# A change to a kernel

A Trainium2 kernel in Tile. Each change is traced through the code before it is run; then its result is given, and at the end why.

## The inputs

From the reference program:

~~~python
D_MODEL = 1024
BATCH = 1
SEQ = 256
DEPTH = 2
BLOCK = 128
EPS = 1e-6
ML_HEADS = 4
ML_HEAD_DIM = 128
ML_WIDTH = ML_HEADS * ML_HEAD_DIM
ML_CONV = 4
SG_GROUPS = 4
SG_GROUP_DIM = 128
SG_WIDTH = SG_GROUPS * SG_GROUP_DIM
FOX_HEADS = 4
FOX_HEAD_DIM = 128
FOX_WIDTH = FOX_HEADS * FOX_HEAD_DIM
DIFF_HEADS = 4
DIFF_QK_DIM = 64
DIFF_V_DIM = 128
DIFF_WIDTH = DIFF_HEADS * DIFF_V_DIM
ROPE_THETA = 500000.0
ROPE_DIMS = DIFF_QK_DIM // 4
D_FF = 2816
N_EXPERTS = 8
TOP_K = 2
D_FF_EXPERT = 3584
EVEN_SPLITS = (ML_WIDTH, ML_WIDTH, ML_WIDTH, ML_WIDTH, 2 * ML_HEADS, SG_WIDTH, SG_WIDTH)
ODD_SPLITS = (FOX_WIDTH, FOX_WIDTH, FOX_WIDTH, FOX_HEADS,
              DIFF_HEADS * 2 * DIFF_QK_DIM, DIFF_HEADS * 2 * DIFF_QK_DIM, DIFF_WIDTH)
EVEN_PROJ = sum(EVEN_SPLITS)
ODD_PROJ = sum(ODD_SPLITS)
kernel_name = "hybrid_mlstm_gmlp_fox_diff_moe"
~~~

The reference program's inputs, by name, type and shape:

~~~text
x: float32 [1, 256, 1024]
even_norm_mix: float32 [1, 1024]
even_w_in: float32 [1, 1024, 3080]
even_ml_conv_w: float32 [1, 4, 1024]
even_ml_conv_b: float32 [1, 1024]
even_ml_gate_b: float32 [1, 2, 4]
even_ml_norm_g: float32 [1, 512]
even_sg_norm_g: float32 [1, 512]
even_sg_w: float32 [1, 4, 128, 128]
even_sg_b: float32 [1, 4, 128]
even_w_out: float32 [1, 1024, 1024]
even_norm_ffn: float32 [1, 1024]
ffn_w_gate_up: float32 [1, 1024, 5632]
ffn_w_down: float32 [1, 2816, 1024]
odd_norm_mix: float32 [1, 1024]
odd_w_in: float32 [1, 1024, 3076]
odd_fox_f_b: float32 [1, 4]
odd_diff_lambda: float32 [1, 4, 64]
odd_diff_norm_g: float32 [1, 128]
odd_w_out: float32 [1, 1024, 1024]
odd_norm_ffn: float32 [1, 1024]
moe_w_router: float32 [1, 1024, 8]
moe_w_gate_up: float32 [1, 8, 1024, 7168]
moe_w_down: float32 [1, 8, 3584, 1024]
final_norm: float32 [1024]
~~~

## The kernel

This version passes the check below. Parts that the changes do not touch are left out, as marked.

~~~python
import math
from contextlib import ExitStack, contextmanager, nullcontext
import numpy as np
import concourse.bass as bass
import concourse.tile as tile
from concourse import mybir
from concourse._compat import with_exitstack
import concourse._compat as _compat
def _warn_once_fixed(msg, *args, **kwargs):
    kwargs.pop("level", None)
    pass
_compat.warn_once_per_call_stack = _warn_once_fixed
_compat.log.warn_once_per_call_stack = _warn_once_fixed
try:
    import concourse.bass as _b
    _b.log.warn_once_per_call_stack = _warn_once_fixed
except Exception:
    pass
F32 = mybir.dt.float32
F32R = mybir.dt.float32r
BF16 = mybir.dt.bfloat16
I32 = mybir.dt.int32
AF = mybir.ActivationFunctionType
OP = mybir.AluOpType
AX = mybir.AxisListType
PSUM = bass.MemoryType.PSUM
D = 1024
S = 256
H = 4
EPS = 1e-6
DFF = 2816
NE = 8
DFE = 3584
NJ = DFE // 512
CAP = 128
NEG = -1.0e30
HL_BUFS = 6
RAW_BUFS = 16
SPARE = 2
SLOTS = (6, 6, 6)
LOOKAHEAD = 2
BA = 1
N1, N2, N3, HALF = 0, 1, 1, 1
LAMBDA_INIT = 0.8 - 0.6 * math.exp(-0.3 * 1)
C_NORM = 0
C_CONVW = 32
C_CONVB = 64
C_SGB = 72
C_MLG = 76
C_DNG = 80
C_GI = 81
C_GF = 82
C_FF = 83
C_COS = 84
C_SIN = 100
N_CONST = 116
@with_exitstack
def body(ctx: ExitStack, tc: tile.TileContext, x_in, cst_in, lam_in, sgg_in, sgw_in, eg_in, fg_in, wr_in, fin_in,
         ew_s, ew_t, ew_o, ff_gu, ff_d, ow_s, ow_t, ow_o, moe_gu, moe_d, out):
    nc = tc.nc
    PE, ACT, DVE, POOL, SP = nc.tensor, nc.scalar, nc.vector, nc.gpsimd, nc.sync
    const = ctx.enter_context(tc.tile_pool(name="const", bufs=1))
    main = ctx.enter_context(tc.tile_pool(name="main", bufs=1))
    hl_p = ctx.enter_context(tc.tile_pool(name="hl", bufs=HL_BUFS))
    raw_p = ctx.enter_context(tc.tile_pool(name="raw", bufs=1))
    pre_stack = ctx.enter_context(ExitStack())
    pre = pre_stack.enter_context(tc.tile_pool(name="pre", bufs=1, side="right"))
    ring = [(raw_p, f"raw{i}") for i in range(RAW_BUFS)]
    spare = [ring.pop() for _ in range(SPARE)]
    def more_slots(n):
        p = ctx.enter_context(tc.tile_pool(name=f"raw_{len(ring)}", bufs=1, reuse_waits="tile"))
        ring.extend((p, f"raw{len(ring)}") for _ in range(n))
    def take(shape, dt, keep=False):
        p, name = slot = ring.pop(0)
        if not keep:
            ring.append(slot)
        r = p.tile(shape, dt, name=name)
        return (r, slot) if keep else r
    def load(src):
        r, slot = take([128, 1024], F32, keep=True)
        SP.dma_start(r if len(src.shape) == 2 else r.rearrange("p (k n) -> p k n", k=2), src)
        return r, slot
    def load_block(src):
        return [load(src[:, HS[h]]) for h in range(2)]
    def split(half, cuts=1):
        r, slot = half
        hi = hl_p.tile([128, 1024], F32R, name="whi")
        p, name = spare[0]
        lo = p.tile([128, 1024], F32R, name=name)
        ring.append(spare.pop(0))
        spare.append(slot)
        n = 1024 // cuts
        for i in range(0, 1024, n):
            done = (ACT.activation(hi[:, i:i + n], r[:, i:i + n], AF.Copy),
                    DVE.tensor_sub(lo[:, i:i + n], r[:, i:i + n], hi[:, i:i + n].bitcast(F32)))
        return hi, lo, done
    def split_cols(srcs):
        halves = [[load(src.rearrange("p (k n) -> p k n", k=2)[:, :, NS[n]]) for src in srcs] for n in range(2)]
        tiles = []
        for half in halves:
            tiles.append([])
            for raw in half:
                hi, lo, _ = split(raw)
                tiles[-1] += [(hi[:, NS[k]], lo[:, NS[k]]) for k in range(2)]
        return tiles
    def split_block(src, k, after=None, loaded=None, cuts=1, log=None):
        if k == 0:
            return split_cols(src)
        tiles = []
        for h, raw in enumerate(loaded or load_block(src)):
            with behind(*(after[h] if after else ())):
                hi, lo, done = split(raw, cuts)
            if log is not None and h == HALF:
                log.append(done)
            n = 2048 // k
            for i in range(k // 2):
                tiles.append((hi[:, i * n:(i + 1) * n], lo[:, i * n:(i + 1) * n]))
        return tiles
    def mm3(o, a, b, first, last):
        PE.matmul(o, a[0], b[0], start=first, stop=False)
        PE.matmul(o, a[0], b[1], start=False, stop=False)
        return PE.matmul(o, a[1], b[0], start=False, stop=last)
    def transpose(o, i, n=128):
        return PE.transpose(o, i, ident[:n, :n])
    def cols(pair, k, sl):
        return pair[0][:, k, sl], pair[1][:, k, sl]
    TS = (slice(0, 128), slice(128, 256))
    NS = (slice(0, 512), slice(512, 1024))
    HS = (slice(0, 1024), slice(1024, 2048))
    cst = const.tile([128, N_CONST], F32, name="cst")
    ACT.dma_start(cst, cst_in)
    x_sb, x_slots = zip(*(take([128, D], F32, keep=True) for _ in range(2)))
    w0 = []
    for n in range(2):
        for t in range(2):
            SP.dma_start(x_sb[t][:, NS[n]], x_in[:, t, NS[n]])
        w0.append(load(ew_s[0][:, HS[n]]))
    egr = pre.tile([128, 8, 8], F32, name="egr")
    ACT.dma_start(egr, eg_in)
    ident = const.tile([128, 128], F32, name="ident")
    POOL.memset(ident, 0.0)
    POOL.affine_select(ident, ident, pattern=[[-1, 128]], base=0, channel_multiplier=1,
                       compare_op=OP.not_equal, fill=1.0)
    ones = const.tile([128, 128], F32, name="ones")
    DVE.memset(ones, 1.0)
    mhalf = const.tile([128, 8], F32, name="mhalf")
    DVE.memset(mhalf, -0.5)
    wr = const.tile([128, 8, 8], F32, name="wr")
    ACT.dma_start(wr, wr_in)
    DVE.tensor_mul(wr, wr, cst[:, C_NORM + 24:C_NORM + 32, None].to_broadcast([128, 8, 8]))
    low = const.tile([128, 8, 8], F32, name="low")
    POOL.affine_select(low, ones[:, None, :8].to_broadcast([128, 8, 8]), pattern=[[1, 8], [-1, 8]],
                       base=0, channel_multiplier=0, compare_op=OP.is_gt, fill=0.0)
    tri = const.tile([128, 128], F32, name="tri")
    POOL.affine_select(tri, ones, pattern=[[1, 128]], base=0, channel_multiplier=-1, compare_op=OP.is_gt, fill=0.0)
    sel = pre.tile([4, 4, 128], F32, name="sel")
    POOL.affine_select(sel, ones[:4, None, :128].to_broadcast([4, 4, 128]), pattern=[[-1, 4], [0, 128]], base=0,
                       channel_multiplier=1, compare_op=OP.is_equal, fill=0.0)
    def junk(n, pool=pre):
        return pool.tile([128, 512], BF16, name="junk")[:, :n]
    def rms_scale(pool, ss, n, name, w, gain=1.0):
        ms = pool.tile([128, w], F32, name=name + "_ms")
        DVE.tensor_scalar(ms, ss, 1.0 / n, EPS, op0=OP.mult, op1=OP.add)
        r = pool.tile([128, w], F32, name=name + "_r")
        POOL.tensor_tensor(r, ms, mhalf[:, :w], op=OP.pow)
        if gain != 1.0:
            r2 = pool.tile([128, w], F32, name=name + "_r2")
            DVE.tensor_scalar(r2, r, gain, None, op0=OP.mult)
            return r2
        return r
    def scale_split(p, g, dst, k0, t):
        f = pre.tile([128, 4, 128], F32, name="ssplit", bufs=2)
        scaled = DVE.tensor_mul(f, p, g[:, :, None].to_broadcast([128, 4, 128]))
        hi, lo = (d[:, k0:k0 + 4, TS[t]] for d in dst)
        return scaled, ACT.activation(hi, f, AF.Copy), DVE.tensor_sub(lo, f, hi.bitcast(F32))
    @contextmanager
    def behind(*instructions):
        with ExitStack() as st:
            for i in instructions:
                st.enter_context(tc.issue_after(i.ins))
            yield
    class Norm:
        def __init__(self, psum, idx):
            self.psum, self.idx, self.n = psum, idx, 0
            self.hT = (main.tile([128, 8, 256], F32R, name="hTh"), main.tile([128, 8, 256], F32R, name="hTl"))
            self.ss = pre.tile([128, 2, 2], F32, name="nss", bufs=2)
        def half(self, t, n, added=None, mm=None):
            self.added, self.n = added, self.n + 1
            if self.n < 4:
                self.turn(t, n)
        def turn(self, t, n):
            xs = x_sb[t][:, NS[n]]
            p = self.psum.tile([128, 4, 128], F32, name="wk")
            for k in range(4):
                transpose(p[:, k], xs[:, k * 128:(k + 1) * 128])
            c0 = C_NORM + 8 * self.idx + 4 * n
            self.last = scale_split(p, cst[:, c0:c0 + 4], self.hT, 4 * n, t)
            if (t, n) != (1, 0):
                self.square(t, n)
        def square(self, t, n):
            with behind(self.last[1]):
                ACT.activation(junk(512), x_sb[t][:, NS[n]], AF.Square, accum_out=self.ss[:, n, t:t + 1])
        def finish(self, *mm):
            with behind(*mm):
                self.turn(1, 1)
            self.square(1, 0)
            with behind(*self.last):
                self.scales()
        def scales(self):
            s = pre.tile([128, 2], F32, name="nsum", bufs=2)
            DVE.tensor_add(s, self.ss[:, 0], self.ss[:, 1])
            self.r = rms_scale(pre, s, D, "n", 2)
        def bcast(self, tag="wk"):
            p = self.psum.tile([128, 256], F32, name=tag)
            for t in range(2):
                PE.matmul(p[:, TS[t]], self.r[:, t:t + 1].to_broadcast([128, 128]), ident, start=True, stop=True)
            self.rb = pre.tile([128, 256], F32, name="rb")
            ACT.activation(self.rb, p, AF.Copy)
    def split_T(psum, y, dst, k0, t, scale=None):
        p = psum.tile([128, 4, 128], F32, name="wk")
        for k in range(4):
            transpose(p[:, k], y[:, k * 128:(k + 1) * 128])
        ts = TS[t]
        if scale is None:
            ACT.activation(dst[0][:, k0:k0 + 4, ts], p, AF.Copy)
            DVE.tensor_sub(dst[1][:, k0:k0 + 4, ts], p, dst[0][:, k0:k0 + 4, ts].bitcast(F32))
        else:
            scale_split(p, scale, dst, k0, t)
    def proj_tok(hT, src0, src1, psum, t_outer=False):
        acc = [psum.tile([128, 512], F32, name="acc") for _ in range(2)]
        w = []
        for kg, src in enumerate((src0, src1)):
# ... lines 233 to 242 left out
    def proj_chan(hT, src, psum, tag="acc", mid=None, **kw):
        acc = [psum.tile([128, 256], F32, name=tag) for _ in range(2)]
        w = split_block(src, 8, **kw)
        for h in range(2):
            for c in range(2):
                for k in range(4 * h, 4 * h + 4):
                    i = mm3(acc[c], (w[k][0][:, TS[c]], w[k][1][:, TS[c]]), (hT[0][:, k], hT[1][:, k]), k == 0, k == 7)
                    if mid and h == c == 0 and k == 1:
                        mid(i)
        return acc
    def gate_weights(pool, raw, width, groups):
        hi, lo = (pool.tile([128, 8, width], F32R, name=n) for n in ("gwh", "gwl"))
        POOL.memset(hi.bitcast(F32), 0.0)
        POOL.memset(lo.bitcast(F32), 0.0)
        for a, b, n in groups:
            ACT.activation(hi[:, :, b:b + n], raw[:, :, a:a + n], AF.Copy)
            DVE.tensor_sub(lo[:, :, b:b + n], raw[:, :, a:a + n], hi[:, :, b:b + n].bitcast(F32))
        return hi, lo
    def gate_proj(gw, hT, psum, mid=None):
        g = psum.tile([gw[0].shape[2], 256], F32, name="wk")
        for k in range(8):
            i = mm3(g, (gw[0][:, k], gw[1][:, k]), (hT[0][:, k], hT[1][:, k]), k == 0, k == 7)
            if mid and k == 3:
                mid(i)
        return g
    def log_sigmoid(pool, z, bias, n):
        az = pool.tile([n, 256], F32, name="lsa")
        ACT.activation(az, z, AF.Abs, bias=bias)
        ACT.activation(az, az, AF.Exp, scale=-1.0)
        ACT.activation(az, az, AF.Ln, bias=1.0)
        lf = pool.tile([n, 256], F32, name="lsf")
        DVE.tensor_scalar(lf, z, bias, 0.0, op0=OP.add, op1=OP.min)
        DVE.tensor_sub(lf, lf, az)
        return lf
    def x_add(acc, t, n):
        xs = x_sb[t][:, NS[n]]
        return DVE.tensor_add(xs, acc, xs)
    def out_proj(yT, src, psum, done):
        acc = [[psum.tile([128, 512], F32, name="acc") for _ in range(2)] for _ in range(2)]
# ... lines 282 to 292 left out
    def even_mixer(psum, pool, nm):
        hT = nm.hT
        qk = []
        for i in range(4):
# ... lines 297 to 302 left out
            zr = pool.tile([128, 2, 256], F32, name="zr", bufs=2)
            cv = pool.tile([128, 2, 256], F32, name="cv", bufs=2)
# ... lines 305 to 313 left out
            o = pool.tile([128, 2, 256], F32, name=f"qk{i}")
# ... lines 315 to 320 left out
        gf = pool.tile([4, 256], F32, name="gf")
        DVE.tensor_mul(gf, gp[32:36], nm.rb[32:36])
        li = pool.tile([4, 256], F32, name="li")
# ... lines 324 to 326 left out
        b_r = pool.tile([4, 256], F32, name="b_r")
        a_r = pool.tile([4, 256], F32, name="a_r")
        M_r = pool.tile([4, 256], F32, name="M_r")
        nM_r = pool.tile([4, 256], F32, name="nM_r")
        fl_r = pool.tile([4, 256], F32, name="fl_r")
        wi_r = pool.tile([4, 128], F32, name="wi_r")
        m1 = pool.tile([4, 1], F32, name="m1")
# ... lines 334 to 343 left out
        va = [pool.tile([128, 4, 129], F32, name=f"va{t}") for t in range(2)]
# ... lines 345 to 349 left out
        cp = psum.tile([128, 2, 3, 4], F32, name="wk")
# ... lines 351 to 354 left out
        col = pool.tile([128, 2, 3, 4], F32, name="col")
        DVE.tensor_copy(col, cp)
        wq = pool.tile([128, 4], F32, name="wq")
        DVE.tensor_scalar(wq, col[:, 1, 2], 128.0 ** -0.5, None, op0=OP.mult)
        wT = []
        for c in range(2):
            mp = psum.tile([128, 4, 128], F32, name="wk")
            for h in range(4):
                PE.matmul(mp[:, h], sel[:, h], nM_r[:, TS[c]], start=True, stop=True)
            we = pool.tile([128, 4, 128], F32, name=f"we{c}")
# ... lines 365 to 369 left out
        kp = psum.tile([128, 4, 128], F32, name="wk")
        for h in range(4):
            transpose(kp[:, h], kT(h)[:, 0:128])
        wk_ = pool.tile([128, 4, 128], F32, name="wk_")
        DVE.tensor_mul(wk_, kp, wT[0][:, :, 127:128].to_broadcast([128, 4, 128]))
        CT = pool.tile([128, 4, 129], F32, name="CT")
        for hh in range(2):
            c_ps = psum.tile([128, 2, 129], F32, name="wk")
# ... lines 378 to 381 left out
        for c in range(2):
            cs = TS[c]
            sp = psum.tile([128, 4, 128], F32, name="wk")
            for h in range(4):
                PE.matmul(sp[:, h], kT(h)[:, cs], qT(h)[:, cs], start=True, stop=True)
            pT = pool.tile([128, 4, 128], F32, name="pT")
            DVE.scalar_tensor_tensor(pT, sp, 128.0 ** -0.5, wT[c], op0=OP.mult, op1=OP.mult)
            nd = pool.tile([128, 4, 129], F32, name="nd")
            for hh in range(2):
                n_ps = psum.tile([128, 2, 129], F32, name="wk")
# ... lines 392 to 396 left out
                else:
                    i_ps = psum.tile([128, 2, 129], F32, name="wk")
                    for h in range(2):
                        PE.matmul(i_ps[:, h], qT(2 * hh + h)[:, cs], CT[:, 2 * hh + h], start=True, stop=True)
                    it = pool.tile([128, 2, 129], F32, name="it")
# ... lines 402 to 404 left out
            den = pool.tile([128, 4], F32, name="den")
# ... lines 406 to 408 left out
            rden = pool.tile([128, 4], F32, name="rden")
            DVE.reciprocal(rden, den)
            hn = pool.tile([128, 4, 128], F32, name="hn", bufs=2)
            DVE.tensor_mul(hn, nd[:, :, 0:128], rden[:, :, None].to_broadcast([128, 4, 128]))
            ss = pool.tile([128, 4], F32, name="mss")
# ... lines 414 to 417 left out
        sgm = pool.tile([128, 4, 128], F32, name="sgm")
        SP.dma_start(sgm, sgw_in)
        POOL.affine_select(sgm, sgm, pattern=[[0, 4], [1, 128]], base=0, channel_multiplier=-1,
                           compare_op=OP.is_ge, fill=0.0)
        sgg = pool.tile([128, 512], F32, name="sgg")
# ... lines 423 to 425 left out
        for t in range(2):
            vs = pool.tile([128, 512], F32, name="t512", bufs=4)
            ACT.activation(vs, acc[t], AF.Gelu_apprx_tanh, scale=nm.r[:, t:t + 1])
            ss = pool.tile([128, 1], F32, name="vss", bufs=2)
            ACT.activation(junk(512), vs, AF.Square, accum_out=ss)
            r = rms_scale(pool, ss, 512, "v", 1)
            vn = pool.tile([128, 512], F32, name="t512", bufs=4)
            DVE.scalar_tensor_tensor(vn, vs, r, sgg, op0=OP.mult, op1=OP.mult)
            mp = psum.tile([128, 4, 128], F32, name="wk")
            for g in range(4):
                PE.matmul(mp[:, g], sgm[:, g], vn[:, g * 128:(g + 1) * 128], start=True, stop=True)
            mx = pool.tile([128, 4, 128], F32, name=f"mx{t}")
# ... lines 438 to 440 left out
        yT = (main.tile([128, 8, 256], F32R, name="yTh"), main.tile([128, 8, 256], F32R, name="yTl"))
        acc = proj_tok(hT, ew_t[4], ew_t[5], psum)
        for t in range(2):
            so = pool.tile([128, 512], F32, name="t512", bufs=4)
            ACT.activation(so, acc[t], AF.Sigmoid, scale=nm.r[:, t:t + 1])
            y = pool.tile([128, 512], F32, name="t512", bufs=4)
# ... lines 447 to 452 left out
        for t in range(2):
            u = pool.tile([128, 512], F32, name="t512", bufs=4)
            ACT.activation(u, acc[t], AF.Gelu_apprx_tanh, scale=nm.r[:, t:t + 1])
            y = pool.tile([128, 512], F32, name="t512", bufs=4)
# ... lines 457 to 459 left out
    def ffn(psum, pool, nm, done):
        hT = nm.hT
        acc = None
        NP = DFF // 256
        acts = {}
        def up(p):
            a = (pool.tile([128, 2, 256], F32R, name="ah", bufs=3), pool.tile([128, 2, 256], F32R, name="al", bufs=3))
# ... lines 467 to 471 left out
            for i in range(2):
                g, u = gu.pop(0) if gu else proj_chan(hT, ff_gu[2 * p + i], psum, "wk")
                gs = pool.tile([128, 256], F32, name="gs", bufs=2)
                DVE.tensor_mul(gs, g, nm.rb)
                sg = pool.tile([128, 256], F32, name="sg", bufs=2)
                ACT.activation(sg, gs, AF.Silu)
                at = pool.tile([128, 256], F32, name="at", bufs=2)
# ... lines 479 to 483 left out
        def down(p):
            w = split_block(ff_d[p], 2)
            a = acts.pop(p)
            for k in range(2):
                for t in range(2):
                    for n in range(2):
                        mm3(acc[t][n], cols(a, k, TS[t]), (w[k][0][:, NS[n]], w[k][1][:, NS[n]]),
                            p == 0 and k == 0, False)
        def last_downs(ps):
            w, a = [], []
            for p in ps:
                w += split_block(ff_d[p], 2)
                a += [cols(acts[p], k, slice(0, 256)) for k in range(2)]
            for t in range(2):
                for n in range(2):
                    for k in range(len(w)):
                        mm3(acc[t][n], (a[k][0][:, TS[t]], a[k][1][:, TS[t]]), (w[k][0][:, NS[n]], w[k][1][:, NS[n]]),
                            False, k == len(w) - 1)
                    done(t, n, x_add(acc[t][n], t, n))
        for p in range(NP):
            up(p)
            if p == 1:
                acc = [[psum.tile([128, 512], F32, name="acc") for _ in range(2)] for _ in range(2)]
# ... lines 507 to 509 left out
    def odd_mixer(psum, nm, release):
        hT = nm.hT
        stack = [ExitStack() for _ in range(3)]
        late, mid, pool = (st.enter_context(tc.tile_pool(name=n, bufs=1, side="right"))
                           for st, n in zip(stack, ("odd_late", "odd_mid", "odd_early")))
        fgr = pool.tile([128, 8, 4], F32, name="fgr")
        SP.dma_start(fgr, fg_in)
        lam4 = pool.tile([128, 4, 64], F32, name="lam4")
        SP.dma_start(lam4, lam_in.to_broadcast([128, 256]).rearrange("p (a b) -> p a b", a=4))
        gw = gate_weights(pool, fgr, 32, ((0, 0, 4),))
        after = [(nm.last[1], nm.added)]
# ... lines 521 to 523 left out
        for i in range(4):
# ... lines 525 to 528 left out
            o = pool.tile([128, 2, 256], F32, name=f"fqk{i}")
# ... lines 530 to 533 left out
        fz = pool.tile([4, 256], F32, name="fz")
        DVE.tensor_mul(fz, gp[0:4], nm.rb[0:4])
        lf = log_sigmoid(pool, fz, cst[0:4, C_FF:C_FF + 1], 4)
        F_r = pool.tile([4, 256], F32, name="F_r")
        DVE.tensor_tensor_scan(F_r, ones[:4, 0:1].to_broadcast([4, 256]), lf, 0.0, op0=OP.mult, op1=OP.add)
        left = pool.tile([36, 4, 256], F32, name="left")
        right = pool.tile([36, 256], F32, name="right")
# ... lines 541 to 547 left out
        mb = mid.tile([128, 256], F32, name="mb")
# ... lines 549 to 551 left out
        ls = pool.tile([128, 2], F32, name="ls")
        lscr = pool.tile([128, 64], F32, name="lscr")
# ... lines 554 to 556 left out
        le = pool.tile([128, 2], F32, name="le")
        ACT.activation(le, ls, AF.Exp)
        nlam = late.tile([128, 1], F32, name="nlam")
# ... lines 560 to 563 left out
        def softmax_rows(lp, nk, n):
            lg = mid.tile([128, n, 256], F32, name="lg", bufs=3)
            mx = mid.tile([128, n], F32, name="mx", bufs=2)
            nm_ = mid.tile([128, n], F32, name="nm", bufs=2)
            sm = mid.tile([128, n], F32, name="sm", bufs=3)
# ... lines 569 to 574 left out
            rs = late.tile([128, n], F32, name="rs", bufs=8)
            DVE.reciprocal(rs, sm)
            return lg, rs
        def transpose_P(pe, nb, name):
            p = psum.tile([128, 2, 128], F32, name="wk")
            for b in range(nb):
                transpose(p[:, b], pe[:, b * 128:(b + 1) * 128])
            o = late.tile([128, nb, 128], F32, name=name)
            ACT.activation(o, p[:, :nb], AF.Copy)
            return o
        foxP, foxR = {}, {}
        for t in range(2):
            nk = 128 * (t + 1)
            for hh in range(2):
                lp = psum.tile([128, 2, 256], F32, name="wk")
# ... lines 590 to 600 left out
        for i in range(2):
            acc = proj_tok(hT, ow_t[2 * i], ow_t[2 * i + 1], psum)
            d = mid.tile([128, 4, 256], F32, name=f"dT{i}")
            for t in range(2):
                z = mid.tile([128, 8, 64], F32, name="dz", bufs=2)
# ... lines 606 to 608 left out
                pr = mid.tile([128, 4, 8, 8], F32, name="pr", bufs=2)
# ... lines 610 to 615 left out
                p = psum.tile([128, 4, 128], F32, name="wk")
# ... lines 617 to 621 left out
        for t in range(2):
            nk = 128 * (t + 1)
            for hh in range(2):
                sm = []
                for j in range(2):
                    js = slice(64 * j, 64 * j + 64)
                    lp = psum.tile([128, 2, 256], F32, name="wk")
# ... lines 629 to 633 left out
                r1 = mid.tile([128, 2], F32, name="r1", bufs=2)
# ... lines 635 to 642 left out
        yT = (main.tile([128, 8, 256], F32R, name="yTh"), main.tile([128, 8, 256], F32R, name="yTl"))
        def values(i, name, t_outer):
            acc = proj_tok(hT, ow_t[2 * i], ow_t[2 * i + 1], psum, t_outer)
            v = []
            for t in range(2):
                vt = late.tile([128, 4, 128], F32, name="val", bufs=3)
                ACT.activation(vt, acc[t].rearrange("p (h d) -> p h d", h=4), AF.Copy, scale=nm.r[:, t:t + 1])
                v.append(vt)
            return v
        def pv(P, v, t):
            o = psum.tile([128, 4, 128], F32, name="wk")
            for h in range(4):
                for b in range(t + 1):
                    PE.matmul(o[:, h], P[t, h][:, b], v[b][:, h], start=b == 0, stop=b == t)
            return o
        v = values(2, "fv", False)
        for t in range(2):
            o = pv(foxP, v, t)
            y = late.tile([128, 512], F32, name="t512", bufs=3)
# ... lines 662 to 666 left out
        for t in range(2):
            o = pv(dP, v, t)
            ss = late.tile([128, 4], F32, name="dss", bufs=2)
# ... lines 670 to 672 left out
            y = late.tile([128, 512], F32, name="t512", bufs=3)
# ... lines 674 to 677 left out
    class Router:
        def __init__(self, psum, pool, rt):
            self.psum, self.pool, self.rt, self.n = psum, pool, rt, 0
            self.slots = pool.tile([128, 2, 128], F32, name="slots")
            POOL.iota(self.slots.rearrange("p a b -> p (a b)"), pattern=[[1, 256]], base=0, channel_multiplier=0,
                      allow_small_or_imprecise_dtypes=True)
            self.hh = main.tile([128, 2, D], F32R, name="hTh")
            self.hl = main.tile([128, 2, D], F32R, name="hTl")
            self.gr = pool.tile([128, 2, 8, 2], F32, name="gr")
            self.selm = pool.tile([128, 2, 8], F32, name="selm")
            self.pos = pool.tile([128, 2, 8], F32, name="pos")
            self.ss = pool.tile([128, 2, 2], F32, name="rss")
            lp = psum.tile([128, 4, 8], F32, name="acc")
            self.lp, self.pp = [lp[:, t] for t in range(2)], lp[:, 2:4]
            self.lg = pool.tile([128, 2, 8], F32, name="rlg")
        def half(self, t, n, added, mm):
            if t == 0:
                self.logits(t, n, self.transposed(t, n))
# ... lines 696 to 716 left out
        def transposed(self, t, n):
            p = self.psum.tile([128, 4, 128], F32, name="wk")
            for k in range(4):
                i = transpose(p[:, k], x_sb[t][:, 512 * n + k * 128:512 * n + (k + 1) * 128])
            xT = self.rt.tile([128, 4, 128], F32, name="xT", bufs=2)
            self.copied = [i, ACT.activation(xT, p, AF.Copy)]
            return xT
        def logits(self, t, n, xT):
            for k in range(4):
                i = PE.matmul(self.lp[t], xT[:, k], wr[:, 4 * n + k], start=n == 0 and k == 0,
                              stop=n == 1 and k == 3)
            return i
        def split(self, t, n):
            xs = x_sb[t][:, NS[n]]
            with behind(self.copied[1]):
                ACT.activation(self.hh[:, t, NS[n]], xs, AF.Copy)
                ACT.activation(junk(512, self.rt), xs, AF.Square, accum_out=self.ss[:, n, t:t + 1])
            self.split_done = DVE.tensor_sub(self.hl[:, t, NS[n]], xs, self.hh[:, t, NS[n]].bitcast(F32))
        def rank(self, t):
# ... lines 736 to 739 left out
            gt = rt.tile([128, 8, 8], F32, name="gt", bufs=2)
            eq = rt.tile([128, 8, 8], F32, name="eq", bufs=2)
# ... lines 742 to 745 left out
            rank = rt.tile([128, 8], F32, name="rank", bufs=2)
            DVE.reduce_sum(rank, gt, axis=AX.X)
            DVE.tensor_scalar(self.selm[:, t], rank, 1.5, None, op0=OP.is_lt)
        def position(self, t):
            pp = self.pp
            PE.matmul(pp[:, t], tri, self.selm[:, t], start=True, stop=t == 0)
            if t:
                PE.matmul(pp[:, t], ones[:, :128], self.selm[:, 0], start=False, stop=True)
            DVE.tensor_copy(self.pos[:, t], pp[:, t])
        def gates(self, psum):
            rt, gr = self.pool, self.gr
            s = rt.tile([128, 2], F32, name="rsum")
            DVE.tensor_add(s, self.ss[:, 0], self.ss[:, 1])
            r = rms_scale(rt, s, D, "r", 2)
            lg, lr = rt.tile([128, 2, 8], F32, name="rl2"), self.lg
            for t in range(2):
                DVE.tensor_scalar(lg[:, t], lr[:, t], r[:, t:t + 1], None, op0=OP.mult)
            mx = rt.tile([128, 2], F32, name="rmx")
# ... lines 764 to 767 left out
            sm = rt.tile([128, 2], F32, name="rsm")
# ... lines 769 to 772 left out
            pp = psum.tile([128, 8], F32, name="tr")
            for t in range(2):
                PE.matmul(pp, ones[:, :128], self.selm[:, t], start=t == 0, stop=t == 1)
            cm = rt.tile([128, 1], F32, name="cm")
            DVE.reduce_max(cm, pp, axis=AX.X)
            self.cnt = rt.tile([128, 1], I32, name="cnt")
            DVE.tensor_copy(self.cnt, cm)
    def experts(psum, pool, rt, half, first=False):
        nonlocal x_sb
        X, OH, OT, G, ACTS, Y = {}, {}, {}, {}, {}, {}
        steps = [(e, j) for e in range(NE) for j in range(NJ)]
        blocks = []
        for i in range(len(steps) + 1):
# ... lines 786 to 792 left out
        def after_split(n):
            i = len(used) + n - 1
            return behind(*log[i]) if 0 <= i < len(log) else nullcontext()
        def next_block():
            while blocks and len(ready) <= LOOKAHEAD:
                ready.append(split_block(*blocks.pop(0), log=log))
            used.append(0)
            return ready.pop(0)
        def one_hot(ep):
            oh = OH[ep] = pool.tile([128, 2, 2, 128], F32R, name="oh")
            for t in range(2):
                for i in range(2):
                    e = 2 * ep + i
                    last = DVE.tensor_scalar(oh[:, t, i], rt.slots[:, half], rt.pos[:, t, e:e + 1],
                                      rt.selm[:, t, e:e + 1], op0=OP.is_equal, op1=OP.mult)
            return last
        def gather(ep):
            oh = OH[ep]
            xt = [main.tile([128, 8, 256], F32R, name=n) for n in ("yTh", "yTl")]
            for q in range(4):
                p = psum.tile([128, 2, 256], F32, name="gu" if ep == 0 and q in (1, 2) else "tr")
# ... lines 814 to 825 left out
        def slot_scales(ep):
            oh = OH.pop(ep)
            for i in range(2):
                e = 2 * ep + i
                p = psum.tile([128, 4, 128], F32, name="tr")
# ... lines 831 to 834 left out
                ot = pool.tile([128, 2, 128], F32R, name="ot", bufs=3)
                ACT.activation(ot, p[:, 0:2], AF.Copy)
                g = pool.tile([128, 2], F32, name="gs", bufs=4)
                DVE.tensor_copy(g, p[:, 2, 0:2])
                OT[e], G[e] = ot, g
        def gate_up(e, j):
# ... lines 841 to 843 left out
            for gu in range(2):
                p = psum.tile([128, 512], F32, name="gu")
# ... lines 846 to 854 left out
            at = pool.tile([128, 512], F32, name="at")
# ... lines 856 to 860 left out
        def turn(e, j):
            at = ACTS[e, j]
            tp = psum.tile([128, 4, 128], F32, name="tr")
            for k in range(4):
                transpose(tp[:, k], at[:, k * 128:(k + 1) * 128])
            if (e, j) == steps[-1]:
                a = take([128, 2, 4, 128], F32R)
                a = [a[:, 0], a[:, 1]]
            else:
                a = [pool.tile([128, 4, 128], F32R, name=n) for n in ("ah", "al")]
            with after_split(N3):
                ACT.activation(a[0], tp, AF.Copy)
                DVE.tensor_sub(a[1], tp, a[0].bitcast(F32))
            ACTS[e, j] = a
        def down(e, j):
            if j == 0:
                Y[e] = [psum.tile([128, 512], F32, name=f"dn{n}") for n in range(2)]
            a = ACTS.pop((e, j))
            last = j == NJ - 1
            if (e, j) == steps[-1]:
                w = next_block()
                y = []
                for n in range(2):
                    for k in range(4):
                        mm = mm3(Y[e][n], cols(a, k, slice(0, 128)), w[n][k], False, k == 3)
                    y.append(gated(e, n))
                with behind(mm):
                    scatter(e, 0, y[0])
                scatter(e, 1, y[1])
                return
            for b in range(2):
                w = next_block()
                order = [(k, n) for k in range(2) for n in range(2)]
                if last and b == 1:
                    order = [(k, n) for n in range(2) for k in range(2)]
                for k, n in order:
                    mm3(Y[e][n], cols(a, 2 * b + k, slice(0, 128)), (w[k][0][:, NS[n]], w[k][1][:, NS[n]]),
                        j == 0 and b == 0 and k == 0, last and b == 1 and k == 1)
            if last:
                for n in range(2):
                    scatter(e, n, gated(e, n))
        def gated(e, n):
            if e == NE - 1:
                y = take([128, 2, 512], F32R)
                y = y[:, 0], y[:, 1]
            else:
                y = [pool.tile([128, 4, 128], F32R, name=i, bufs=BA).rearrange("p k n -> p (k n)") for i in ("ah", "al")]
            g = G[e][:, 0:1]
            ACT.activation(y[0], Y[e][n], AF.Copy, scale=g)
            DVE.scalar_tensor_tensor(y[1], Y[e][n], g, y[0].bitcast(F32), op0=OP.mult, op1=OP.subtract)
            return y
        def scatter(e, n, y):
            for t in range(2):
                p = psum.tile([128, 512], F32, name="gu" if e == NE - 1 else "tr")
                PE.matmul(p, OT[e][:, t], y[0], start=True, stop=False)
                PE.matmul(p, OT[e][:, t], y[1], start=False, stop=True)
                x_add(p, t, n)
        prev = None
# ... lines 919 to 928 left out
        for e in range(NE):
            for j in range(NJ):
# ... lines 931 to 944 left out
                if prev is not None:
                    if (e, j) == steps[-1]:
                        turn(e, j)
                    down(*prev)
# ... lines 949 to 952 left out
    def final_norm(psum, pool, fbc, tmp):
        junk = psum.tile([128, 512], F32, name="gu")
        ss = pool.tile([128, 2, 2], F32, name="fss")
        ms = pool.tile([128, 2], F32, name="fms")
        r = pool.tile([128, 2], F32, name="fr")
        xf = [tmp[:, NS[t]] for t in range(2)]
        for n in range(2):
            for t in range(2):
                ACT.activation(junk, x_sb[t][:, NS[n]], AF.Square, accum_out=ss[:, t, n:n + 1])
                if n == 0:
                    POOL.tensor_mul(xf[t], x_sb[t][:, NS[0]], fbc[:, NS[0]])
                    DVE.tensor_scalar(ms[:, t:t + 1], ss[:, t, 0:1], 1.0 / D, EPS, op0=OP.mult, op1=OP.add)
                else:
                    last = DVE.tensor_scalar(ms[:, t:t + 1], ss[:, t, 1:2], 1.0 / D, ms[:, t:t + 1], op0=OP.mult, op1=OP.add)
                    POOL.tensor_tensor(r[:, t:t + 1], ms[:, t:t + 1], mhalf[:, 0:1], op=OP.pow)
        for t in range(2):
            rows = out[t * 128:(t + 1) * 128]
            ACT.activation(xf[t], xf[t], AF.Copy, scale=r[:, t:t + 1])
            ACT.dma_start(rows[:, NS[0]], xf[t])
            o = pool.tile([128, 512], F32, name=("ah", "al")[t])
            with behind(last):
                DVE.scalar_tensor_tensor(o, x_sb[t][:, NS[1]], r[:, t:t + 1], fbc[:, NS[1]], op0=OP.mult, op1=OP.mult)
            SP.dma_start(rows[:, NS[1]], o)
    def release(stage):
        more_slots(SLOTS[stage])
    with tc.tile_pool(name="psA", bufs=4, space=PSUM) as psum:
# ... lines 979 to 987 left out
        with tc.tile_pool(name="even", bufs=1, side="right") as pool:
# ... lines 989 to 991 left out
        with tc.tile_pool(name="ffn", bufs=1, side="right") as pool:
# ... lines 993 to 996 left out
        moe = ctx.enter_context(tc.tile_pool(name="moe", bufs=1, side="right"))
        with tc.tile_pool(name="rt", bufs=1, side="right") as rt_p:
# ... lines 999 to 1002 left out
    psum = ctx.enter_context(tc.tile_pool(name="psB", bufs=1, space=PSUM, reuse_waits="tile"))
    class Ps:
        def tile(self, shape, dt, name):
            return psum.tile(shape, dt, name=name, bufs={"tr": 2, "gu": 4}.get(name, 1))
    ex = ctx.enter_context(tc.tile_pool(name="ex", bufs=1, side="right"))
    fin = []
    ps = Ps()
    experts(ps, ex, rt, 0, True)
    final_norm(ps, ex, *fin)
    n_max = nc.values_load(rt.cnt[0:1, 0:1], min_val=0, max_val=S)
    with tc.If(n_max > CAP):
        experts(ps, ex, rt, 1)
        final_norm(ps, ex, *fin)
def _k4(w):
    n = w.shape[1] // 512
    return w.reshape(2, 4, 128, n, 512).transpose(3, 0, 2, 1, 4).reshape(n, 2, 128, 2048)
def _k8(w):
    n = w.shape[1] // 256
    return w.reshape(8, 128, n, 256).transpose(2, 1, 0, 3).reshape(n, 128, 2048)
def _k2(w):
    n = w.shape[0] // 256
    return w.reshape(n, 2, 128, 1024).transpose(0, 2, 1, 3).reshape(n, 128, 2048)
def _lay(i):
    f = np.float32
    a = {}
    a["x"] = i["x"].reshape(2, 128, D).transpose(1, 0, 2)
    cst = np.zeros((128, N_CONST), f)
    for n, name in enumerate(("even_norm_mix", "even_norm_ffn", "odd_norm_mix", "odd_norm_ffn")):
        cst[:, C_NORM + 8 * n:C_NORM + 8 * n + 8] = i[name].reshape(8, 128).T
    cst[:, C_CONVW:C_CONVW + 32] = i["even_ml_conv_w"].reshape(4, 8, 128).transpose(2, 1, 0).reshape(128, 32)
    cst[:, C_CONVB:C_CONVB + 8] = i["even_ml_conv_b"].reshape(8, 128).T
    cst[:, C_SGB:C_SGB + 4] = i["even_sg_b"].reshape(4, 128).T
    cst[:, C_MLG:C_MLG + 4] = i["even_ml_norm_g"].reshape(4, 128).T
    cst[:, C_DNG] = i["odd_diff_norm_g"].reshape(128)
    cst[0:4, C_GI] = i["even_ml_gate_b"][0, 0]
    cst[0:4, C_GF] = i["even_ml_gate_b"][0, 1]
    cst[0:4, C_FF] = i["odd_fox_f_b"][0]
    inv = f(500000.0) ** (-np.arange(8, dtype=f) / f(8))
    ang = np.arange(S, dtype=f)[:, None] * inv[None, :]
    cst[:, C_COS:C_COS + 16] = np.cos(ang).reshape(2, 128, 8).transpose(1, 0, 2).reshape(128, 16)
    cst[:, C_SIN:C_SIN + 16] = np.sin(ang).reshape(2, 128, 8).transpose(1, 0, 2).reshape(128, 16)
    a["cst"] = cst
    a["lam"] = i["odd_diff_lambda"].reshape(1, 256)
    a["sgg"] = i["even_sg_norm_g"].reshape(1, 512)
    a["sgw"] = i["even_sg_w"][0].transpose(2, 0, 1)
    w = i["even_w_in"][0]
    a["eg"] = w[:, 2048:2056].reshape(8, 128, 8).transpose(1, 0, 2)
    wo = i["odd_w_in"][0]
    a["fg"] = wo[:, 1536:1540].reshape(8, 128, 4).transpose(1, 0, 2)
    a["wr"] = i["moe_w_router"][0].reshape(8, 128, 8).transpose(1, 0, 2)
    a["fin"] = i["final_norm"].reshape(1, D)
    a["ew_s"] = _k8(w[:, 0:1024])
    a["ew_t"] = _k4(np.concatenate([w[:, 1024:1536], w[:, 2568:3080], w[:, 1536:2048], w[:, 2056:2568]], 1)
                    ).reshape(8, 128, 2048)
    a["ew_o"] = _k2(i["even_w_out"][0])
    a["ff_gu"] = _k8(i["ffn_w_gate_up"][0].reshape(D, 2, 22, 128).transpose(0, 2, 1, 3).reshape(D, 2 * DFF))
    a["ff_d"] = _k2(i["ffn_w_down"][0])
    a["ow_s"] = _k8(wo[:, 0:1024])
    a["ow_t"] = _k4(np.concatenate([wo[:, 1540:2052], wo[:, 2052:2564], wo[:, 1024:1536], wo[:, 2564:3076]], 1)
                    ).reshape(8, 128, 2048)
    a["ow_o"] = _k2(i["odd_w_out"][0])
    a["moe_gu"] = i["moe_w_gate_up"][0].reshape(NE, 2, 4, 128, 2, NJ, 512).transpose(0, 5, 4, 1, 3, 2, 6).reshape(
        NE, NJ, 2, 2, 128, 2048)
    a["moe_d"] = i["moe_w_down"][0].reshape(NE, 14, 2, 128, 1024).transpose(0, 1, 3, 2, 4).reshape(NE, 14, 128, 2048)
    return a
def kernel(**inputs):
    import concourse.bacc as _bacc
    import concourse.tile as _tile
    from concourse import mybir as _mybir
    from concourse.bass_utils import run_bass_kernel_spmd as _run
    nc = _bacc.Bacc("TRN2", target_bir_lowering=False, num_devices=1)
    arrays, args = {}, []
    for name, a in _lay({k: np.asarray(v) for k, v in inputs.items()}).items():
        a = np.ascontiguousarray(a)
        arrays[f"in_{name}_dram"] = a
        args.append(nc.dram_tensor(f"in_{name}_dram", a.shape, _mybir.dt.from_np(a.dtype), kind="ExternalInput").ap())
    args.append(nc.dram_tensor("out_0_dram", (S, D), _mybir.dt.from_np(np.dtype("float32")),
                               kind="ExternalOutput").ap())
    with _tile.TileContext(nc) as tc:
        body(tc, *args)
    r = _run(nc, [arrays], core_ids=[0])
    return r.results[0]["out_0_dram"].reshape(1, S, D)
~~~

## The check

Each version is built for the chip and then run in the instruction-level simulator with its race detector on. The run must end, and the outputs must be finite and agree with the reference within bounds. A version can fail by a data race, a semaphore race, a deadlock, NaN or inf, wrong values, a read of memory that it has not written, or a refusal by the build. The simulator fills memory that was never written with NaN and refuses most reads of bytes that still belong to an earlier tile. Tile gives a tile its slot at its first write; tiles of one tag take their slots in the order in which the code first writes them, while other ready work may be reordered; a deadlock over slots is found when the kernel is built. The race detector takes semaphore waits and drains, with what follows from them, as order. Queue order serves between TensorE's matmuls and transposes, except in the row-tile case below; on another engine it does not order a compute instruction's write after an earlier compute instruction's read, whatever the distance. It also counts as data races, when nothing orders them, two engines on one PSUM bank and 32-partition quadrant, reads included; two matmuls from different row tiles of one tiling mode into one bank and quadrant; and two Pool instructions in which different Q7 cores both read or both write the same 16 partitions, the cores being counted from each operand's start partition. A wait on an engine's compute instruction covers its earlier compute instructions. Most reads of SBUF or PSUM bytes last written under another tensor's name are refused, padding included.

## Change 1, to the kernel above

~~~diff
--- before.py
+++ after.py
@@ -37,6 +37,7 @@
 HL_BUFS = 6
 RAW_BUFS = 16
 SPARE = 2
+CUTS = ((2, 2), (2, 2))
 SLOTS = (6, 6, 6)
 LOOKAHEAD = 2
 BA = 1
@@ -76,12 +77,12 @@
             ring.append(slot)
         r = p.tile(shape, dt, name=name)
         return (r, slot) if keep else r
-    def load(src):
+    def load(*srcs):
         r, slot = take([128, 1024], F32, keep=True)
-        SP.dma_start(r if len(src.shape) == 2 else r.rearrange("p (k n) -> p k n", k=2), src)
+        n = 1024 // len(srcs)
+        for i, src in enumerate(srcs):
+            SP.dma_start(r[:, i * n:(i + 1) * n], src)
         return r, slot
-    def load_block(src):
-        return [load(src[:, HS[h]]) for h in range(2)]
     def split(half, cuts=1):
         r, slot = half
         hi = hl_p.tile([128, 1024], F32R, name="whi")
@@ -95,19 +96,19 @@
                     DVE.tensor_sub(lo[:, i:i + n], r[:, i:i + n], hi[:, i:i + n].bitcast(F32)))
         return hi, lo, done
     def split_cols(srcs):
-        halves = [[load(src.rearrange("p (k n) -> p k n", k=2)[:, :, NS[n]]) for src in srcs] for n in range(2)]
+        raws = [[load(*(src[k, :, NS[n]] for k in range(2))) for src in srcs] for n in range(2)]
         tiles = []
-        for half in halves:
+        for n, half in enumerate(raws):
             tiles.append([])
-            for raw in half:
-                hi, lo, _ = split(raw)
-                tiles[-1] += [(hi[:, NS[k]], lo[:, NS[k]]) for k in range(2)]
-        return tiles
+            for i, raw in enumerate(half):
+                hi, lo, done = split(raw, CUTS[n][i])
+                tiles[n] += [(hi[:, NS[k]], lo[:, NS[k]]) for k in range(2)]
+        return tiles, done
     def split_block(src, k, after=None, loaded=None, cuts=1, log=None):
         if k == 0:
             return split_cols(src)
         tiles = []
-        for h, raw in enumerate(loaded or load_block(src)):
+        for h, raw in enumerate(loaded or [load(src[h]) for h in range(2)]):
             with behind(*(after[h] if after else ())):
                 hi, lo, done = split(raw, cuts)
             if log is not None and h == HALF:
@@ -126,7 +127,6 @@
         return pair[0][:, k, sl], pair[1][:, k, sl]
     TS = (slice(0, 128), slice(128, 256))
     NS = (slice(0, 512), slice(512, 1024))
-    HS = (slice(0, 1024), slice(1024, 2048))
     cst = const.tile([128, N_CONST], F32, name="cst")
     ACT.dma_start(cst, cst_in)
     x_sb, x_slots = zip(*(take([128, D], F32, keep=True) for _ in range(2)))
@@ -134,7 +134,7 @@
     for n in range(2):
         for t in range(2):
             SP.dma_start(x_sb[t][:, NS[n]], x_in[:, t, NS[n]])
-        w0.append(load(ew_s[0][:, HS[n]]))
+        w0.append(load(ew_s[0][n]))
     egr = pre.tile([128, 8, 8], F32, name="egr")
     ACT.dma_start(egr, eg_in)
     ident = const.tile([128, 128], F32, name="ident")
@@ -779,7 +779,7 @@
             DVE.tensor_copy(self.cnt, cm)
     def experts(psum, pool, rt, half, first=False):
         nonlocal x_sb
-        X, OH, OT, G, ACTS, Y = {}, {}, {}, {}, {}, {}
+        X, OH, OT, G, ACTS, Y, tail = {}, {}, {}, {}, {}, {}, []
         steps = [(e, j) for e in range(NE) for j in range(NJ)]
         blocks = []
         for i in range(len(steps) + 1):
@@ -878,15 +878,21 @@
             a = ACTS.pop((e, j))
             last = j == NJ - 1
             if (e, j) == steps[-1]:
-                w = next_block()
+                w, done = next_block()
                 y = []
                 for n in range(2):
                     for k in range(4):
                         mm = mm3(Y[e][n], cols(a, k, slice(0, 128)), w[n][k], False, k == 3)
-                    y.append(gated(e, n))
+                    with behind(*done):
+                        y.append(gated(e, n))
                 with behind(mm):
-                    scatter(e, 0, y[0])
-                scatter(e, 1, y[1])
+                    p = list(scatter(e, 0, y[0]))
+                with behind(y[1][2]):
+                    for t in range(2):
+                        x_add(p[t], t, 0)
+                for t in range(2):
+                    PE.matmul(tail[t], OT[e][:, t], y[1][0], start=False, stop=False)
+                    PE.matmul(tail[t], OT[e][:, t], y[1][1], start=False, stop=True)
                 return
             for b in range(2):
                 w = next_block()
@@ -898,7 +904,8 @@
                         j == 0 and b == 0 and k == 0, last and b == 1 and k == 1)
             if last:
                 for n in range(2):
-                    scatter(e, n, gated(e, n))
+                    for t, p in enumerate(scatter(e, n, gated(e, n))):
+                        x_add(p, t, n)
         def gated(e, n):
             if e == NE - 1:
                 y = take([128, 2, 512], F32R)
@@ -907,14 +914,14 @@
                 y = [pool.tile([128, 4, 128], F32R, name=i, bufs=BA).rearrange("p k n -> p (k n)") for i in ("ah", "al")]
             g = G[e][:, 0:1]
             ACT.activation(y[0], Y[e][n], AF.Copy, scale=g)
-            DVE.scalar_tensor_tensor(y[1], Y[e][n], g, y[0].bitcast(F32), op0=OP.mult, op1=OP.subtract)
-            return y
+            last = DVE.scalar_tensor_tensor(y[1], Y[e][n], g, y[0].bitcast(F32), op0=OP.mult, op1=OP.subtract)
+            return *y, last
         def scatter(e, n, y):
             for t in range(2):
-                p = psum.tile([128, 512], F32, name="gu" if e == NE - 1 else "tr")
+                p = psum.tile([128, 512], F32, name="tr")
                 PE.matmul(p, OT[e][:, t], y[0], start=True, stop=False)
                 PE.matmul(p, OT[e][:, t], y[1], start=False, stop=True)
-                x_add(p, t, n)
+                yield p
         prev = None
         if first:
             ready.append(split_block(*blocks.pop(0), after=((), rt.early), log=log))
@@ -945,33 +952,37 @@
                 if prev is not None:
                     if (e, j) == steps[-1]:
                         turn(e, j)
+                        for t in range(2):
+                            tail.append(psum.tile([128, 512], F32, name="gu"))
+                            PE.matmul(tail[t], ident, x_sb[t][:, NS[1]], start=True, stop=False)
                     down(*prev)
                 if (e, j) != steps[-1]:
                     turn(e, j)
                 prev = (e, j)
         down(*prev)
-    def final_norm(psum, pool, fbc, tmp):
-        junk = psum.tile([128, 512], F32, name="gu")
+        return tail
+    def final_norm(psum, pool, tail, fbc, tmp):
+        junk = psum.tile([128, 512], F32, name="dn0")
         ss = pool.tile([128, 2, 2], F32, name="fss")
         ms = pool.tile([128, 2], F32, name="fms")
         r = pool.tile([128, 2], F32, name="fr")
         xf = [tmp[:, NS[t]] for t in range(2)]
-        for n in range(2):
-            for t in range(2):
-                ACT.activation(junk, x_sb[t][:, NS[n]], AF.Square, accum_out=ss[:, t, n:n + 1])
-                if n == 0:
-                    POOL.tensor_mul(xf[t], x_sb[t][:, NS[0]], fbc[:, NS[0]])
-                    DVE.tensor_scalar(ms[:, t:t + 1], ss[:, t, 0:1], 1.0 / D, EPS, op0=OP.mult, op1=OP.add)
-                else:
-                    last = DVE.tensor_scalar(ms[:, t:t + 1], ss[:, t, 1:2], 1.0 / D, ms[:, t:t + 1], op0=OP.mult, op1=OP.add)
-                    POOL.tensor_tensor(r[:, t:t + 1], ms[:, t:t + 1], mhalf[:, 0:1], op=OP.pow)
+        for t in range(2):
+            xs = x_sb[t][:, NS[0]]
+            ACT.activation(junk, xs, AF.Square, accum_out=ss[:, t, 0:1])
+            POOL.tensor_mul(xf[t], xs, fbc[:, NS[0]])
+            DVE.tensor_scalar(ms[:, t:t + 1], ss[:, t, 0:1], 1.0 / D, EPS, op0=OP.mult, op1=OP.add)
+        for t in range(2):
+            ACT.activation(junk, tail[t], AF.Square, accum_out=ss[:, t, 1:2])
+            last = DVE.tensor_scalar(ms[:, t:t + 1], ss[:, t, 1:2], 1.0 / D, ms[:, t:t + 1], op0=OP.mult, op1=OP.add)
+            POOL.tensor_tensor(r[:, t:t + 1], ms[:, t:t + 1], mhalf[:, 0:1], op=OP.pow)
         for t in range(2):
             rows = out[t * 128:(t + 1) * 128]
             ACT.activation(xf[t], xf[t], AF.Copy, scale=r[:, t:t + 1])
             ACT.dma_start(rows[:, NS[0]], xf[t])
             o = pool.tile([128, 512], F32, name=("ah", "al")[t])
             with behind(last):
-                DVE.scalar_tensor_tensor(o, x_sb[t][:, NS[1]], r[:, t:t + 1], fbc[:, NS[1]], op0=OP.mult, op1=OP.mult)
+                DVE.scalar_tensor_tensor(o, tail[t], r[:, t:t + 1], fbc[:, NS[1]], op0=OP.mult, op1=OP.mult)
             SP.dma_start(rows[:, NS[1]], o)
     def release(stage):
         more_slots(SLOTS[stage])
@@ -1007,21 +1018,21 @@
     ex = ctx.enter_context(tc.tile_pool(name="ex", bufs=1, side="right"))
     fin = []
     ps = Ps()
-    experts(ps, ex, rt, 0, True)
-    final_norm(ps, ex, *fin)
+    tail = experts(ps, ex, rt, 0, True)
+    final_norm(ps, ex, tail, *fin)
     n_max = nc.values_load(rt.cnt[0:1, 0:1], min_val=0, max_val=S)
     with tc.If(n_max > CAP):
-        experts(ps, ex, rt, 1)
-        final_norm(ps, ex, *fin)
+        for t in range(2):
+            DVE.tensor_copy(x_sb[t][:, NS[1]], tail[t])
+        final_norm(ps, ex, experts(ps, ex, rt, 1), *fin)
 def _k4(w):
     n = w.shape[1] // 512
-    return w.reshape(2, 4, 128, n, 512).transpose(3, 0, 2, 1, 4).reshape(n, 2, 128, 2048)
+    return w.reshape(2, 2, 2, 128, n, 512).transpose(4, 0, 1, 3, 2, 5).reshape(2 * n, 2, 128, 1024)
 def _k8(w):
     n = w.shape[1] // 256
-    return w.reshape(8, 128, n, 256).transpose(2, 1, 0, 3).reshape(n, 128, 2048)
+    return w.reshape(2, 4, 128, n, 256).transpose(3, 0, 2, 1, 4).reshape(n, 2, 128, 1024)
 def _k2(w):
-    n = w.shape[0] // 256
-    return w.reshape(n, 2, 128, 1024).transpose(0, 2, 1, 3).reshape(n, 128, 2048)
+    return w.reshape(w.shape[0] // 256, 2, 128, 1024)
 def _lay(i):
     f = np.float32
     a = {}
@@ -1052,18 +1063,16 @@
     a["wr"] = i["moe_w_router"][0].reshape(8, 128, 8).transpose(1, 0, 2)
     a["fin"] = i["final_norm"].reshape(1, D)
     a["ew_s"] = _k8(w[:, 0:1024])
-    a["ew_t"] = _k4(np.concatenate([w[:, 1024:1536], w[:, 2568:3080], w[:, 1536:2048], w[:, 2056:2568]], 1)
-                    ).reshape(8, 128, 2048)
+    a["ew_t"] = _k4(np.concatenate([w[:, 1024:1536], w[:, 2568:3080], w[:, 1536:2048], w[:, 2056:2568]], 1))
     a["ew_o"] = _k2(i["even_w_out"][0])
     a["ff_gu"] = _k8(i["ffn_w_gate_up"][0].reshape(D, 2, 22, 128).transpose(0, 2, 1, 3).reshape(D, 2 * DFF))
     a["ff_d"] = _k2(i["ffn_w_down"][0])
     a["ow_s"] = _k8(wo[:, 0:1024])
-    a["ow_t"] = _k4(np.concatenate([wo[:, 1540:2052], wo[:, 2052:2564], wo[:, 1024:1536], wo[:, 2564:3076]], 1)
-                    ).reshape(8, 128, 2048)
+    a["ow_t"] = _k4(np.concatenate([wo[:, 1540:2052], wo[:, 2052:2564], wo[:, 1024:1536], wo[:, 2564:3076]], 1))
     a["ow_o"] = _k2(i["odd_w_out"][0])
-    a["moe_gu"] = i["moe_w_gate_up"][0].reshape(NE, 2, 4, 128, 2, NJ, 512).transpose(0, 5, 4, 1, 3, 2, 6).reshape(
-        NE, NJ, 2, 2, 128, 2048)
-    a["moe_d"] = i["moe_w_down"][0].reshape(NE, 14, 2, 128, 1024).transpose(0, 1, 3, 2, 4).reshape(NE, 14, 128, 2048)
+    a["moe_gu"] = i["moe_w_gate_up"][0].reshape(NE, 2, 2, 2, 128, 2, NJ, 512).transpose(
+        0, 6, 5, 1, 2, 4, 3, 7).reshape(NE, NJ, 2, 2, 2, 128, 1024)
+    a["moe_d"] = i["moe_w_down"][0].reshape(NE, 14, 2, 128, 1024)
     return a
 def kernel(**inputs):
     import concourse.bacc as _bacc
~~~

### Trace

1. The hunks, in order.
- `CUTS`: a new constant, 2 everywhere.
- `load(*srcs)`: one DMA per source into column ranges of a ring tile; `load_block` removed.
- `split_cols`: two [128,512] DMAs per raw tile, `cuts=2`, returns `(tiles, done)`.
- `split_block`: loads `src[h]` in place of `src[:, HS[h]]`.
- `HS` removed; `w0` loads `ew_s[0][n]`.
- `experts`: new list `tail`.
- Last `down`: unpacks `done`; n=0 scatter goes to tag "tr"; n=1 accumulates into `tail[t]` with `start=False`.
- `scatter` becomes a generator, always "tr"; `gated` returns a third item.
- At `steps[-1]`: two "gu" tiles seeded by `PE.matmul(tail[t], ident, x_sb[t][:, NS[1]], start=True, stop=False)`, placed between `turn(e, j)` and `down(*prev)`.
- `final_norm`: `junk` moves to "dn0"; the upper half is read from `tail`.
- `tc.If`: copies `tail` into `x_sb`, then a second pass.
- Host layouts `_k4`, `_k8`, `_k2`, `moe_gu`, `moe_d`.

2. Do the layouts give the same bytes per half?
- `_k8`: the old columns were k·256+c, so half h held k=4h..4h+3. The new reshape is (h, kk, p, n, c) → (n, h, p, kk, c), with row = (4h+kk)·128+p. Same content.
- `_k2`: the old half h was row block k=h; the new `[n][h]` is rows 256n+128h+p. Same content.
- `_k4`: the old index was 2n+g, columns kk·512+c, half h holding kk=2h,2h+1. The new dims (g, h, j, p, n, c) transpose to (n, g, h, p, j, c) and reshape to (2n, 2, 128, 1024), with row = (4g+2h+j)·128+p. `ew_t[4]`, `ew_t[5]` still name n=2.
- `moe_gu`: new dims (e, g, h, j, p, gu, J, c) → (e, J, gu, g, h, p, j, c). The leading four indices match the old (e, J, gu, g).
- `moe_d`: as `_k2`.
The layouts agree with `src[h]`.

3. `split_cols`. The old load put `src[p, k, NS[n]]` at raw columns k·512. The new one puts `src[k, :, NS[n]]` at `r[:, i*512:(i+1)*512]` with i=k, so both DMAs together cover 1024 columns. `split` with `cuts=2` runs i=0 and i=512, writing all of `hi` and `lo`. The count of `take` calls stays four. The lines that fill `blocks` are left out; the printed `if k == 0: return split_cols(src)` feeds the unpack `w, done = next_block()`. The uses of `HS` and `load_block` in the printed lines are all removed.

4. Is the seed taken after every earlier update of `x_sb[t][:, NS[1]]`? `NJ = 3584 // 512 = 7`, so `steps[-1] = (7, 6)`.
- Trip (1,0): `down((0,6))` has `last` true and adds expert 0 into `x_sb`.
- Trip (7,0): `down((6,6))` adds expert 6, the last `x_add` on n=1.
- Trip (7,6): `turn(7,6)`, the seeds, then `down((7,5))`. There j=5, `last` is false, and no `x_add` runs.
- After the loop, `down((7,6))` adds expert 7 into `tail`.
The seed reads x with experts 0..6 included, and Tile orders the PE read after the DVE write of the same tile. Nothing adds into the upper half of `x_sb` afterwards in this pass.

5. Does the open group in `tail[t]` keep its written-bits? The Trainium skill, PSUM — Partial Sum Buffer, says a first matmul clears the bits of its own 2 KiB bank only, and later matmuls without the flag add where the bit is set. `tail[t]` is [128,512] fp32, 2048 bytes per partition, a whole bank. The seed writes all 128 partitions and 512 columns and sets every bit. Between seed and accumulation the `start=True` matmuls go to the "tr" banks; `Y[7]` continues in "dn0", "dn1". No clear reaches a `tail` bank, so `tail` = x + OTᵀ·hi + OTᵀ·lo.

6. Operand legality of the seed. Both `ident` and `x_sb` are F32 in SBUF at partition 0, N=512, one bank. The same F32×F32 form stands in `bcast` and `position`. The later two matmuls have F32R on both sides. The group thus mixes F32 and F32R matmuls; each writes fp32 to PSUM, and the accumulate flag acts per instruction. The Trainium skill does not say that one group needs one operand dtype. An identity product in F32 returns x to fp32 matmul precision.

7. PSUM slots: "tr" 2 + "gu" 4 + "dn0" 1 + "dn1" 1 = 8 banks, unchanged.
- "gu" at (7,6): `gate_up` takes two tiles (its readers are partly left out, and `turn(7,6)` already depends on `at`). The two `tail` tiles take the slots of step (7,5), whose readers are earlier in program order. No cycle arises.
- "tr": `tp` of `turn(7,6)` is read by ACT and DVE into `a`. `list(scatter(e, 0, y[0]))` then holds two tiles, which equals `bufs` 2. Both previous holders are released without waiting on `x_add`.
- For e<7 the generator keeps the old order: matmuls, `x_add`, next t.
- "dn0": `junk` waits for the release of `Y[7][0]`, read in `gated(7,0)`, which precedes `final_norm`.

8. The new `behind` edges. `done` is the last ACT/DVE pair of `split_cols`, traced earlier and needed by `mm3` on `w[1][3]` only. `gated(7,0)` behind it needs nothing that `done` waits for in return; the eight-tile use of "whi" (four for `split_cols`, `HL_BUFS` 6) is unchanged. `x_add(p[t], t, 0)` sits behind `y[1][2]`, which needs `Y[7][1]`. All `mm3` of n=1 precede the scatter through `behind(mm)`. The tail matmuls wait on `y[1]` alone. The edges all point backwards in program order.

9. `final_norm`. ACT reads `tail[t]` ("gu" bank) and writes `junk` ("dn0" bank): a 4-byte PSUM write, different banks. DVE later reads `tail[t]` in `scalar_tensor_tensor(o, tail[t], r, fbc...)`, its single PSUM tensor input. Can ACT and DVE meet on one bank? The DVE read needs `r[:, t]` ← POOL pow ← `ms[:, t]` ← `ss[:, t, 1:2]`, the accumulator output of that same ACT read. The DVE read of `tail[0]` and the ACT read of `tail[1]` are on different banks. POOL touches only SBUF operands. `ss` and `ms` are written for both halves before use.

10. The `tc.If` block. `tail` stays live into the block, holding two of four "gu" slots until `DVE.tensor_copy(x_sb[t][:, NS[1]], tail[t])`, the block's first instructions. They depend on nothing inside the block, so the slots free before the second pass needs four. The lower half of `x_sb` already holds expert 7 through `x_add(p[t], t, 0)`. The build traces the block whatever `n_max` is; a tile read across the boundary also occurs for `x_sb` and `fbc`, though here it is a PSUM tile whose slot is reused inside. With 256 tokens, top 2 and 8 experts the mean count is 64, so `n_max > 128` is unlikely at run time. `nonlocal x_sb` is reassigned, if at all, in lines left out.

11. Weighing. No printed line shows a certain fault. Possible ones, by order met: a build refusal or slot deadlock over `tail` crossing into `tc.If`, or over the mixed F32/F32R group; then wrong values from the seed. The riskiest new access is the `start=False` accumulation into `tail[t]`. It is closed by the seed `PE.matmul(tail[t], ident, x_sb[t][:, NS[1]], start=True, stop=False)`, which owns a whole bank and follows expert 6's `x_add`. The version is expected to pass.

Verdict before the run: it passes the check (chance of passing: 73 in 100).

### Result

The version passed the check.

## Why change 1 passed

A near version deadlocked:

~~~text
DeadlockException: Deadlock detected!
Tile gu_23508 (needed by I-23512, InstActivation from kernel.py::972) is waiting for a slot of tag 'gu' (without tag= or offset=, a tile's tag is its name) of pool 'psB' (bufs=4); all of that tag's slots are held by gu_13986, gu_13988, gu_23402, gu_23404.
If the tiles on a line above must be live at the same time, raise bufs= for their tag or give some of them another tag.
  line 1090, in kernel: with _tile.TileContext(nc) as tc:
~~~

From that version to this one:

~~~diff
--- before.py
+++ after.py
@@ -963,5 +963,5 @@
         return tail
     def final_norm(psum, pool, tail, fbc, tmp):
-        junk = psum.tile([128, 512], F32, name="gu")
+        junk = psum.tile([128, 512], F32, name="dn0")
         ss = pool.tile([128, 2, 2], F32, name="fss")
         ms = pool.tile([128, 2], F32, name="fms")
~~~

The tightest place is the "gu" tag: `Ps.tile` gives it four slots, and the change keeps two of them as `tail` from the last expert step through `final_norm`. After the first pass they live on into `tc.If`, where `DVE.tensor_copy(x_sb[t][:, NS[1]], tail[t])` reads them.

The near version left `junk = psum.tile([128, 512], F32, name="gu")`, and the build found a deadlock: `gu_23508`, needed by the activation I-23512, waits while `gu_13986`, `gu_13988`, `gu_23402` and `gu_23404` hold all four slots. Counted from the hunk header, line 972 is the first `ACT.activation(junk, xs, ...)`, so the waiter is `junk`. The message does not say which tiles the holders are, but the numbers of each pair lie two apart, as they do where one seed matmul stands between the two `tail` tiles: they are the first pass's `tail` pair and the second pass's, and the waiter belongs to the `final_norm` inside the block. So the first pair kept its slots through the block although its last readers open it: the message still lists it among the holders there. The second pair is freed only after `ACT.activation(junk, tail[t], AF.Square, ...)`, which writes `junk`: 2 + 2 + 1 = 5 live tiles for 4 slots.

`name="dn0"` removes the fifth. That slot's previous holder, `Y[e][0]` of expert 7, is last read in `gated`, which needs nothing from `final_norm`. The kernel before the change also named `junk` "gu", but there each "gu" tile of the last expert's scatter was read by `x_add` in the same pass, and no printed line reads a "gu" tile across into the block.

The trace in hindsight. Step 7 names the protecting line, `junk` on "dn0", but the trace missed why it is needed and ranked the `start=False` accumulation riskiest.

Step 10 is false: "the slots free before the second pass needs four". The near version's message shows the first-pass pair, `gu_13986` and `gu_13988`, still holding slots at the block's `final_norm`; the second pass has two.

Step 8 does not derive its eight-tile use of "whi"; `split_cols` takes four of those tiles, as the step itself says in brackets.

Step 7's `gate_up` readers, step 3's `blocks` and step 10's `x_sb` rested on left-out lines.

The result settles that the build accepts `tail` crossing into `tc.If` and the mixed F32/F32R group; the chip is not run, and no output shows whether the block executed.

To carry over. When a change keeps PSUM tiles alive across a `tc.If` boundary, count their slots as held for the whole block. Then add up every tile of that tag live inside it, scratch outputs included, against `bufs`.
